# A change to a kernel

A Trainium2 kernel in Tile for eight cores. Each change is traced through the code before it is run; then its result is given, and at the end why.

## The inputs

From the reference program:

~~~python
D_MODEL = 1024
BATCH = 1
SEQ = 1024
DEPTH = 1
DEC_BATCH = 1
DEC_SEQ = 256
PAST_LEN = 128
D_CONV = D_MODEL
CONV_WIDTH = 3
D_MLSTM = D_MODEL
N_MLSTM_HEADS = 4
HEAD_DIM = D_MLSTM // N_MLSTM_HEADS
CHUNK = 128
N_GATE_SLOTS = 4
D_IN = 4 * D_CONV + 5 * D_MLSTM + N_GATE_SLOTS * N_MLSTM_HEADS + 2 * D_MODEL
EPS = 1e-6
NEG_BIG = -1e30
kernel_name = "hybrid_conv_mlstm_bidir_encoder"
_drawn_inputs = setup_float32
def setup_float32(seed: int = 0) -> dict:
    key = jax.random.key(0)
    ks = jax.random.split(key, 20)
    f32 = jnp.float32
    D = D_MODEL
    nrm = lambda k, shape, s: jax.random.normal(k, shape, f32) * s
    forget_base = 3.0 + jnp.linspace(0.0, 3.0, N_MLSTM_HEADS, dtype=f32)
    b_gates = jnp.stack([
        nrm(ks[0], (DEPTH, N_MLSTM_HEADS), 0.1),
        forget_base + nrm(ks[1], (DEPTH, N_MLSTM_HEADS), 0.1),
        nrm(ks[2], (DEPTH, N_MLSTM_HEADS), 0.1),
        forget_base + nrm(ks[3], (DEPTH, N_MLSTM_HEADS), 0.1),
    ], axis=1)
    return {
        "x_prompt": nrm(ks[4], (BATCH, SEQ, D), 1.0),
        "x_sample": nrm(ks[5], (DEC_BATCH, DEC_SEQ, D), 1.0),
        "c_prompt": nrm(ks[6], (BATCH, D), 1.0),
        "c_sample": nrm(ks[7], (DEC_BATCH, D), 1.0),
        "w_ada": nrm(ks[8], (DEPTH, D, 3 * D), 0.1 * D ** -0.5),
        "b_ada": nrm(ks[9], (DEPTH, 3 * D), 0.02),
        "norm_g": 1.0 + nrm(ks[10], (DEPTH, D), 0.02),
        "w_in": nrm(ks[11], (DEPTH, D, D_IN), D ** -0.5),
        "b_gates": b_gates,
        "conv_w": nrm(ks[12], (DEPTH, CONV_WIDTH, D_CONV), CONV_WIDTH ** -0.5),
        "conv_b": nrm(ks[13], (DEPTH, D_CONV), 0.02),
        "mh_norm_g": 1.0 + nrm(ks[14], (DEPTH, D_MLSTM), 0.02),
        "w_proj_conv": nrm(ks[15], (DEPTH, D_CONV, D), D_CONV ** -0.5),
        "w_proj_mlstm": nrm(ks[16], (DEPTH, D_MLSTM, D), D_MLSTM ** -0.5),
        "w_out": nrm(ks[17], (DEPTH, D, D), D ** -0.5),
        "final_norm_g": 1.0 + nrm(ks[18], (D,), 0.02),
    }
def setup_float32(seed=0):
    import zlib
    import numpy as np
    out = dict(_drawn_inputs(seed))
    spreads = {}
    factors = {'b_ada': 6.929,
     'norm_g': 8.0,
     'b_gates': 4.101,
     'conv_b': 172.109,
     'mh_norm_g': 200.0,
     'w_proj_mlstm': 3.117,
     'final_norm_g': 22.149}
    for name, (base, spread) in spreads.items():
        noise = np.random.default_rng([zlib.crc32(name.encode()), seed]).standard_normal(out[name].shape)
        drawn = base * np.exp(spread * noise) if base else spread * noise
        out[name] = jnp.asarray(drawn.astype(out[name].dtype))
    for name, factor in factors.items():
        out[name] = (out[name] * factor).astype(out[name].dtype)
    return out
def setup_inputs():
    return {k: jnp.asarray(v).astype(jnp.bfloat16) for k, v in setup_float32(0).items()}
~~~

## The kernel

This version passes the check below. Parts that the changes do not touch are left out, as marked.

~~~python
import numpy as np
import concourse.bass as bass
import concourse.tile as tile
from concourse import mybir
BF = mybir.dt.bfloat16
F16 = mybir.dt.float16
F32 = mybir.dt.float32
ALU = mybir.AluOpType
ACT = mybir.ActivationFunctionType
AX = mybir.AxisListType
EPS = 1e-6
NEG = -1.0e30
NCH = 12
G8 = [list(range(8))]
ALLAX = ("core_a", "core_b", "hbm")
def input_shard_spec():
    return {
        "w_ada": (None, None, ALLAX),
        "b_ada": (None, ALLAX),
    }
def _tables():
    ident = np.eye(128, dtype=np.float32)
    s = np.arange(128)[:, None]
    t = np.arange(128)[None, :]
    mf = np.where(s <= t, 0.0, NEG).astype(np.float32)
    mb = np.where(s >= t, 0.0, NEG).astype(np.float32)
# ... lines 27 to 30 left out
    core = np.zeros((8, 128, 4), np.float32)
    for p in range(8):
# ... lines 33 to 35 left out
        core[p, :, 3] = 16.0 * (1 - p % 2)
    return const, ident.astype(np.float16), sel, core
def kernel(tc, ins, outs):
    nc = tc.nc
# ... lines 40 to 44 left out
    V, S, PE, GP, SP = nc.vector, nc.scalar, nc.tensor, nc.gpsimd, nc.sync
    x_p, x_s = ins["x_prompt"], ins["x_sample"]
    w_in = ins["w_in"]
    COL = dict(cb=0, cc=1024, cx=2048, cz=3072, q=4096, k=5120, v=6144, o=7168, mz=8192)
    GPRE, GMERGE = 9216, 9232
    with (
        tc.sbuf_pool(name="sb", bufs=1) as sb,
        tc.sbuf_pool(name="wk", bufs=2) as wk,
        tc.psum_pool(name="ps", bufs=1) as ps,
    ):
        def pmm(shape, dt=F32, name="mm"):
            return ps.tile(shape, dt, tag="mm", bufs=6, name=name)
        def ptr(shape, dt=F32, name="tr"):
            return ps.tile(shape, dt, tag="tr", bufs=2, name=name)
        ET = mybir.EngineType
        order = tc.manual_schedule(engines={ET.PE, ET.DVE, ET.Activation, ET.SP, ET.Pool})
        order.__enter__()
        wada = sb.tile([128, 8, 384], BF, name="wada", tag="wadagm")
        cT = sb.tile([128, 2, 8], BF, name="cT")
        S.dma_start(out=cT[:, 0, :], in_=ins["c_prompt"][0, :].rearrange("(p j) -> p j", j=8))
        S.dma_start(out=cT[:, 1, :], in_=ins["c_sample"][0, :].rearrange("(p j) -> p j", j=8))
        badar = sb.tile([1, 384], BF, name="badar")
        SP.dma_start(out=badar[:], in_=ins["b_ada"][:, :])
        ng8 = sb.tile([8, 128], BF, name="ng8")
        SP.dma_start(out=ng8[:], in_=ins["norm_g"][0, :].rearrange("(i p) -> i p", p=128))
        SP.dma_start(out=wada[:], in_=ins["w_ada"][0].rearrange("(p j) c -> p j c", j=8))
        identh = sb.tile([128, 128], F16, name="identh")
        SP.dma_start(out=identh[:], in_=identh_d[:, :])
        def pvec(name, src, n, dt=BF):
            t_ = sb.tile([128, n], dt, name=name)
            GP.dma_start(out=t_[:], in_=src)
            return t_
        wg16 = sb.tile([128, 8, 16], BF, name="wg16")
        GP.dma_start(out=wg16[:], in_=w_in[0, :, GPRE:GPRE + 16].rearrange("(k p) c -> p k c", p=128))
        bg = sb.tile([128, 16], BF, name="bg")
        GP.dma_start(out=bg[:], in_=ins["b_gates"].rearrange("o a b -> o (a b)").to_broadcast([128, 16]))
        pid = nc.partition_id()
# ... lines 82 to 84 left out
        for tb in range(5):
            t_ = sb.tile([128, 1024], BF, name=f"x{tb}", tag=f"x{tb}")
# ... lines 87 to 90 left out
        ss = sb.tile([128, 6], F32, name="ss")
        V.memset(ss[:], 1024.0)
        epsc = sb.tile([128, 1], F32, name="epsc")
        V.memset(epsc[:], EPS)
        vt = sb.tile([128, 5, 257], BF, name="vt")
        V.memset(vt[:, :, 256:257], 1.0)
        onesr = sb.tile([2, 1], F32, name="onesr")
        V.memset(onesr[:], 1.0)
        onesb = sb.tile([128, 1], BF, name="onesb")
        V.memset(onesb[:], 1.0)
        onesr2 = sb.tile([1, 2], BF, name="onesr2")
        V.memset(onesr2[:], 1.0)
        identb = sb.tile([128, 128], BF, name="identb")
        V.tensor_copy(out=identb[:], in_=identh[:])
        ngb = sb.tile([128, 8], F32, name="ngb")
# ... lines 106 to 109 left out
        V.tensor_copy(out=ngb[:], in_=png[:])
# ... lines 111 to 114 left out
        mymod = sb.tile([128, 6], F32, name="mymod")
        modi = V.tensor_copy(out=mymod[:].rearrange("p (i c) -> p i c", c=2), in_=pmod[:])
        allmod = sb.tile([128, 8, 6], F32, name="allmod")
        with tc.collective(replica_groups=G8, shared_outs=[allmod[:]], sems=1) as cc:
            cc.remote_dma_broadcast_einops(allmod[:], mymod[:], remote_sem=cc.sems[0], repeat="R p f -> S p R f")
            cc.wait_inc(cc.sems[0], 16, acquire=[allmod[:]])
        def gated(eng, out, in_):
            i_ = eng.dma_start(out=out, in_=in_)
            tc.add_manual_dep(i_.ins, modi.ins.name, mybir.DependencyInfo(mybir.DependencyClass.Sync, mybir.DependencyReason.DATA), reason="after the modulation send")
            return i_
        def wchunk(name):
            return sb.tile([128, 8, 260], BF, name=name, tag="wch", bufs=NCH)
        def wload(name, src, gate_=False):
            t_ = wchunk(name)
            (gated if gate_ else SP.dma_start)(*((SP,) if gate_ else ()), out=t_[:, :, 0:256], in_=src.rearrange("(k p) c -> p k c", p=128))
            return t_
        def wcols(name, off):
            return wload(name, w_in[0, :, bass.ds(hh * 256 + off, 256)], True)
        wvg = wchunk("wvg")
        gated(SP, wvg[:, :, 0:256], w_in[0, :, bass.ds(hh * 256 + COL["v"], 256)].rearrange("(k p) c -> p k c", p=128))
        wkk = wcols("wk", COL["k"])
        xh = sb.tile([2, 1024], BF, name="xh", tag="xhs")
        gated(SP, xh[0:1, :], x_p[0, bass.ds(512 - rr, 1), :])
        gated(SP, xh[1:2, :], x_s[0, bass.ds(128 - rr, 1), :])
        const = sb.tile([128, 384], F32, name="const")
        gated(SP, const[:], const_d[:, :])
        identf = const[:, 0:128]
        ident2 = identf[0:2, 0:2]
        wq = wcols("wq", COL["q"])
        sel = sb.tile([2, 256], F32, name="sel")
        gated(SP, sel[:], sel_d[:, :])
        u01 = sb.tile([128, 4], F32, name="u01")
        gated(SP, u01[:], core_d[bass.ds(pid, 1), :, :].rearrange("o p c -> (o p) c"))
        wmz = wcols("wmz", COL["mz"])
        wo = wcols("wo", COL["o"])
        wcc = wcols("wcc", COL["cc"])
        wcx = wcols("wcx", COL["cx"])
        wcb = wcols("wcb", COL["cb"])
        wcz = wcols("wcz", COL["cz"])
        cw = sb.tile([128, 2, 3], BF, name="cw")
        for i in range(3):
            gated(GP, cw[:, :, i], ins["conv_w"][0, i, bass.ds(hh * 256, 256)].rearrange("(b p) -> p b", p=128))
        cbias = sb.tile([128, 2], BF, name="cbias")
        gated(GP, cbias[:], ins["conv_b"][0, bass.ds(hh * 256, 256)].rearrange("(b p) -> p b", p=128))
        mhg = sb.tile([128, 2], BF, name="mhg")
        gated(GP, mhg[:], ins["mh_norm_g"][0, bass.ds(hh * 256, 256)].rearrange("(b p) -> p b", p=128))
        fgc = sb.tile([128, 8], BF, name="fgc")
        gated(GP, fgc[:], ins["final_norm_g"].rearrange("(i p) -> p i", p=128))
        xo_p = sb.tile([128, 1024], BF, name="xo_p")
        gated(SP, xo_p[:], x_p[0, bass.ds(rr * 512 + hh * 128, 128), :])
        xo_s = sb.tile([32, 1024], BF, name="xo_s")
        gated(SP, xo_s[:], x_s[0, bass.ds(rr * 128 + hh * 32, 32), :])
        wm = [wload(f"wm{i}", w_in[0, :, GMERGE + 256 * i:GMERGE + 256 * (i + 1)]) for i in range(8)]
        wpm = [wload(f"wpm{i}", ins["w_proj_mlstm"][0, :, 256 * i:256 * (i + 1)]) for i in range(4)]
        wpc = [wload(f"wpc{i}", ins["w_proj_conv"][0, :, 256 * i:256 * (i + 1)]) for i in range(4)]
        wou = [wload(f"wou{i}", ins["w_out"][0, :, 256 * i:256 * (i + 1)]) for i in range(4)]
        mhalf = sb.tile([128, 5], F32, name="mhalf")
        GP.memset(mhalf[:], -0.5)
        rstd = sb.tile([128, 6], F32, name="rstd")
        sqj = sb.tile([128, 1024], BF, name="sqj", tag="sqj")
        sqv = sb.tile([128, 1024], BF, name="sqv", tag="u")
        xn = [None] * 6
        hT = sb.tile([128, 8, 642], F16, name="hT")
        pts = [pmm([128, 4, 128], F16, name="pts") for _ in range(2)]
        ptp = [pmm([128, 2, 512], F16, name="ptp") for _ in range(4)]
        def sumsq(tb):
            np_ = 128 if tb < 5 else 2
            xx = xt[tb] if tb < 5 else xh
            if tb in (1, 3):
                V.scalar_tensor_tensor(out=sqv[0:np_, :], in0=xx[:], scalar=1.0, in1=xx[:], op0=ALU.mult, op1=ALU.mult, accum_out=ss[0:np_, tb:tb + 1])
            else:
                S.activation(out=sqj[0:np_, :], in_=xx[:], func=ACT.Square, accum_out=ss[0:np_, tb:tb + 1])
        def normed(g0, g1, dst):
            S.activation(out=rstd[:, g0:g1], in_=ss[:, g0:g1], func=ACT.Ln, scale=1.0 / 1024, bias=epsc[:, 0:1])
            S.activation(out=rstd[:, g0:g1], in_=rstd[:, g0:g1], func=ACT.Exp, scale=-0.5)
            for tb in range(g0, g1):
                np_ = 128 if tb < 5 else 2
                xx = xt[tb] if tb < 5 else xh
                xn[tb] = xx[:].bitcast(F16)
                V.tensor_scalar(out=xn[tb], in0=xx[:], scalar1=rstd[0:np_, tb:tb + 1], scalar2=None, op0=ALU.mult)
                for k in range(8):
                    PE.transpose(dst(tb, k), xn[tb][:, k * 128:(k + 1) * 128], identh[0:np_, 0:np_])
        for tb in range(5):
            sumsq(tb)
            if tb in (1, 3):
                normed(tb - 1, tb + 1, lambda tb_, k: ptp[k // 2][:, k % 2, tb_ * 128:(tb_ + 1) * 128])
        normed(4, 5, lambda tb_, k: pts[k // 4][:, k % 4, :])
        V.tensor_copy(out=wvg[:, :, 256:260], in_=wg16[:].rearrange("p k (s h) -> p k s h", h=4)[:, :, :, bass.ds(hv, 1)].rearrange("p k s o -> p k (s o)"))
        bg4 = sb.tile([128, 4], F32, name="bg4")
        V.tensor_copy(out=bg4[:], in_=bg[:].rearrange("p (s h) -> p s h", h=4)[:, :, bass.ds(hv, 1)].rearrange("p s o -> p (s o)"))
        modv = allmod[:].rearrange("p r (i c) -> p (r i) c", c=2)
        gs = sb.tile([128, 2, 8], F32, name="gs")
        for c in range(2):
            V.scalar_tensor_tensor(out=gs[:, c, :], in0=modv[:, 8:16, c], scalar=1.0, in1=ngb[:], op0=ALU.add, op1=ALU.mult)
        shp = modv[:, 0:8, :]
        def evict(c, k, a, b, src, on_v):
            if on_v:
                V.tensor_scalar(out=hT[:, k, a:b], in0=src, scalar1=gs[:, c, k:k + 1], scalar2=shp[:, k, c:c + 1], op0=ALU.mult, op1=ALU.add)
            else:
                S.activation(out=hT[:, k, a:b], in_=src, func=ACT.Identity, scale=gs[:, c, k:k + 1], bias=shp[:, k, c:c + 1])
        for k in range(8):
            evict(0, k, 0, 512, ptp[k // 2][:, k % 2, :], k < 5)
        for k in range(8):
            evict(1, k, 512, 640, pts[k // 4][:, k % 4, :], k // 4 == 0)
        gate = sb.tile([128, 2, 8], F32, name="gate")
        V.tensor_copy(out=gate[:].rearrange("p c k -> p k c"), in_=modv[:, 16:24, :])
        pth = ptr([128, 8, 2], F16, name="pth")
        sumsq(5)
        normed(5, 6, lambda tb_, k: pth[:, k, :])
        for c in range(2):
            hal = wk.tile([128, 8], F32, name="hal")
            V.tensor_tensor(out=hal[:], in0=pth[:, :, c], in1=gs[:, c, :], op=ALU.mult)
            V.tensor_tensor(out=hT[:, :, 640 + c], in0=hal[:], in1=shp[:, :, c], op=ALU.add)
        hown = sb.tile([128, 8, 160], F16, name="hown")
        gph = GP.partition_id() // 2
        GP.tensor_copy(out=hown[:, :, 0:128], in_=hT[:, :, bass.ds(gph * 128, 128)])
        GP.tensor_copy(out=hown[:, :, 128:160], in_=hT[:, :, bass.ds(gph * 32 + 512, 32)])
        cwf = sb.tile([128, 2, 3], F32, name="cwf")
        V.tensor_scalar(out=cwf[:], in0=cw[:], scalar1=0.5, scalar2=None, op0=ALU.mult)
        cbf = sb.tile([128, 2], F32, name="cbf")
        V.tensor_scalar(out=cbf[:], in0=cbias[:], scalar1=0.5, scalar2=None, op0=ALU.mult)
        mhf = sb.tile([128, 2], F32, name="mhf")
        V.tensor_scalar(out=mhf[:], in0=mhg[:], scalar1=0.25, scalar2=None, op0=ALU.mult)
        fgf = sb.tile([128, 8], F32, name="fgf")
        V.tensor_copy(out=fgf[:], in_=fgc[:])
        ghalf = sb.tile([128, 2, 8], F32, name="ghalf")
        V.tensor_scalar(out=ghalf[:], in0=gate[:], scalar1=0.5, scalar2=None, op0=ALU.mult)
        order.__exit__(None, None, None)
        order = tc.manual_schedule(engines={ET.PE})
        order.__enter__()
        gt = sb.tile([128, 5, 4], F32, name="gt")
        for tb in range(5):
            pv = pmm([128, 260], name="pv")
            for k in range(8):
                PE.matmul(pv[:], lhsT=hT[:, k, tb * 128:(tb + 1) * 128], rhs=wvg[:, k, :], start=(k == 0), stop=(k == 7))
            S.activation(out=vt[:, tb, 0:256], in_=pv[:, 0:256], func=ACT.Copy)
            V.tensor_tensor(out=gt[:, tb, :], in0=pv[:, 256:260], in1=bg4[:], op=ALU.add)
        lf2 = sb.tile([128, 5, 2], F32, name="lf2")
        i2 = sb.tile([128, 5, 2], F32, name="i2")
        g4 = gt[:].rearrange("p t (d s) -> p t d s", s=2)
        V.tensor_copy(out=i2[:], in_=g4[:, :, :, 0])
        nab = wk.tile([128, 5, 2], F32, name="nab")
        fpre = wk.tile([128, 5, 2], F32, name="fpre")
        V.tensor_copy(out=fpre[:], in_=g4[:, :, :, 1])
        V.scalar_tensor_tensor(out=nab[:], in0=fpre[:], scalar=-1.0, in1=fpre[:], op0=ALU.mult, op1=ALU.min)
        S.activation(out=nab[:], in_=nab[:], func=ACT.Exp)
        S.activation(out=nab[:], in_=nab[:], func=ACT.Ln, bias=1.0)
        V.scalar_tensor_tensor(out=lf2[:], in0=fpre[:], scalar=0.0, in1=nab[:], op0=ALU.min, op1=ALU.subtract)
        def proj_T(w_, blk, a, b, p_):
            for k in range(8):
                PE.matmul(p_[:, 0:b - a], lhsT=w_[:, k, blk * 128:(blk + 1) * 128], rhs=hT[:, k, a:b], start=(k == 0), stop=(k == 7))
        CH = ((0, 320), (320, 640))
        zm = sb.tile([128, 2, 640], BF, name="zm", tag="x4")
        def gates_block(blk):
            for a, b in CH:
                pz = pmm([128, 320], name="pz")
                proj_T(wmz, blk, a, b, pz)
                tz = wk.tile([128, 320], F32, name="tz", tag="tz")
                S.activation(out=tz[:], in_=pz[:], func=ACT.Tanh, scale=0.5)
                V.scalar_tensor_tensor(out=tz[:], in0=tz[:], scalar=1.0, in1=pz[:], op0=ALU.add, op1=ALU.mult)
                po = pmm([128, 320], name="po")
                proj_T(wo, blk, a, b, po)
                to = wk.tile([128, 320], F32, name="to", tag="yb")
                S.activation(out=to[:], in_=po[:], func=ACT.Tanh, scale=0.5)
                V.scalar_tensor_tensor(out=zm[:, blk, a:b], in0=to[:], scalar=1.0, in1=tz[:], op0=ALU.add, op1=ALU.mult)
        ytmp = sb.tile([128, 4, 2560], BF, name="ytmp", tag="big2")
        y8c, y8m = (ytmp[:, i, :].rearrange("p (s f) -> p s f", s=8) for i in range(2))
        yac, yam = (ytmp[:, 2 + i, :].rearrange("p (s f) -> p s f", s=8) for i in range(2))
        yc, ym = (v_.rearrange("p (h r) (b t) -> p h r b t", r=2, b=2)[:, :, 0] for v_ in (y8c, y8m))
        def conv_u(blk):
            u = sb.tile([128, 644], F32, name=f"u{blk}", tag="u")
            for a, b in ((0, 321), (321, 642)):
                pc = pmm([128, 321], name="pc")
                proj_T(wcc, blk, a, b, pc)
                ccs = wk.tile([128, 321], F32, name="ccs")
# ... lines 290 to 294 left out
                else:
                    V.tensor_tensor(out=u[:, 322:513], in0=ccs[:, 0:191], in1=px[:, 0:191], op=ALU.mult)
                    V.tensor_tensor(out=u[:, 515:643], in0=ccs[:, 191:319], in1=px[:, 191:319], op=ALU.mult)
                    hv2 = wk.tile([128, 2], F32, name="hv2")
# ... lines 299 to 303 left out
            y = sb.tile([128, 642], F32, name=f"yconv{blk}")
# ... lines 305 to 308 left out
        def conv_y(blk, y):
            for a, b, ya in ((0, 512, 0), (512, 640, 514)):
# ... lines 311 to 313 left out
                yb = wk.tile([128, 512], F32, name="yb", tag="yb")
# ... lines 315 to 317 left out
                tz = wk.tile([128, 512], F32, name="tcz", tag="tz")
# ... lines 319 to 322 left out
        kT = sb.tile([128, 2, 640], F16, name="kT")
        qT = sb.tile([128, 2, 640], F16, name="qT")
        CH = ((0, 320), (320, 640))
        for blk in range(2):
# ... lines 327 to 330 left out
        LF = sb.tile([2, 640], F32, name="LF", tag="r0")
        II = sb.tile([2, 640], F32, name="II", tag="r1")
        for src, dst in ((lf2, LF), (i2, II)):
# ... lines 334 to 340 left out
        Bd = [sb.tile([2, 640], F32, name=f"Bd{d}", tag=f"r{2+d}") for d in range(2)]
        Md = [sb.tile([2, 640], F32, name=f"Md{d}") for d in range(2)]
        Ad = [LF, II]
        SEQ = ((0, 512), (512, 640))
        def dsl(t_, a, b, d):
            v_ = t_[:, a:b]
            return v_ if d == 0 else v_[:, ::-1]
# ... lines 348 to 353 left out
        for blk in range(2):
# ... lines 355 to 359 left out
        for tb in range(5):
# ... lines 361 to 363 left out
        bcol = sb.tile([128, 5, 2], F32, name="bcol")
        mcol = sb.tile([128, 5, 2], F32, name="mcol")
# ... lines 366 to 368 left out
        ib = sb.tile([128, 5, 2], F32, name="ib")
        V.tensor_tensor(out=ib[:], in0=i2[:], in1=bcol[:], op=ALU.subtract)
# ... lines 371 to 376 left out
        bL = sb.tile([128, 2, 2], F32, name="bL")
        mE = sb.tile([128, 2, 2], F32, name="mE")
        V.tensor_copy(out=bL[:], in_=pend[:, :, :, 0])
        V.tensor_tensor(out=mE[:], in0=pend[:, :, :, 1], in1=bL[:], op=ALU.max)
        mEb = sb.tile([128, 2], BF, name="mEb")
        mEs = sb.tile([128, 2], F32, name="mEs")
        V.tensor_scalar(out=mEs[:], in0=mE[:, :, 0], scalar1=u01[:, 1:2], scalar2=None, op0=ALU.mult)
        V.scalar_tensor_tensor(out=mEs[:], in0=mE[:, :, 1], scalar=u01[:, 0:1], in1=mEs[:], op0=ALU.mult, op1=ALU.add)
        V.tensor_copy(out=mEb[:], in_=mEs[:])
        bLs = sb.tile([128, 2], F32, name="bLs")
        V.tensor_scalar(out=bLs[:], in0=bL[:, :, 0], scalar1=u01[:, 1:2], scalar2=None, op0=ALU.mult)
        V.scalar_tensor_tensor(out=bLs[:], in0=bL[:, :, 1], scalar=u01[:, 0:1], in1=bLs[:], op0=ALU.mult, op1=ALU.add)
        V.tensor_tensor(out=bLs[:], in0=bLs[:], in1=mEb[:], op=ALU.subtract)
        ibs = sb.tile([128, 5], F32, name="ibs")
        V.tensor_scalar(out=ibs[:], in0=ib[:, :, 0], scalar1=u01[:, 1:2], scalar2=None, op0=ALU.mult)
        V.scalar_tensor_tensor(out=ibs[:], in0=ib[:, :, 1], scalar=u01[:, 0:1], in1=ibs[:], op0=ALU.mult, op1=ALU.add)
        wst = sb.tile([128, 5], F32, name="wst")
        S.activation(out=wst[:, 0:4], in_=ibs[:, 0:4], func=ACT.Exp, bias=bLs[:, 0:1])
        S.activation(out=wst[:, 4:5], in_=ibs[:, 4:5], func=ACT.Exp, bias=bLs[:, 1:2])
        gates_block(0)
        kt = sb.tile([128, 5, 256], F16, name="kt", tag="x0")
        vw = sb.tile([128, 5, 257], F16, name="vw", tag="x1")
        for tb in range(5):
# ... lines 400 to 404 left out
        NST = 2 * 2 * 257 + 2
        mystate = sb.tile([128, NST], F16, name="mystate")
# ... lines 407 to 413 left out
        V.tensor_copy(out=mystate[:, NST - 2:NST].bitcast(BF), in_=mEb[:])
        allst = sb.tile([128, 8, NST], F16, name="allst", tag="big")
        with tc.collective(replica_groups=G8, shared_outs=[allst[:]], sems=1) as cc:
            cc.remote_dma_broadcast_einops(allst[:], mystate[:], remote_sem=cc.sems[0], repeat="R p f -> S p R f")
            cc.wait_inc(cc.sems[0], 16, acquire=[allst[:]])
        Abc = [sb.tile([128, 640], F32, name=f"Abc{d}", tag=f"x{2+d}") for d in range(2)]
        for d in range(2):
# ... lines 421 to 425 left out
        for sj in range(5):
# ... lines 427 to 430 left out
            for d in range(2):
# ... lines 432 to 437 left out
                D = sb.tile([128, hi - lo], BF, name=f"D{sj}_{d}")
                dg = wk.tile([128, 128], F32, name="dg", bufs=3)
# ... lines 440 to 446 left out
                W_ = D
# ... lines 448 to 452 left out
        pst_t = sb.tile([128, NST], F16, name="pst_t")
        gpid = GP.partition_id()
        GP.tensor_copy(out=pst_t[:], in_=allst[:].rearrange("p (h r) f -> p h r f", r=2)[:, bass.ds(gpid // 2, 1), bass.ds(1 - gpid % 2, 1), :].rearrange("p a o f -> p (a o f)"))
        mrec = sb.tile([128, 2], F32, name="mrec")
        V.tensor_copy(out=mrec[:], in_=pst_t[:, NST - 2:NST].bitcast(BF))
        mt = sb.tile([128, 2, 5], F32, name="mt")
        fac = sb.tile([128, 2, 5], F32, name="fac")
        pfac = sb.tile([128, 2, 5], F32, name="pfac")
        emm = sb.tile([128, 2, 5], F32, name="emm")
        for d in range(2):
            mp = sb.tile([128, 2], F32, name=f"mp{d}")
            V.tensor_scalar(out=mp[:], in0=mrec[:], scalar1=u01[:, d:d + 1], scalar2=None, op0=ALU.mult)
            bp = sb.tile([128, 5], F32, name=f"bp{d}")
# ... lines 466 to 470 left out
        S.activation(out=fac[:], in_=fac[:], func=ACT.Exp)
        S.activation(out=pfac[:], in_=pfac[:], func=ACT.Exp)
        S.activation(out=emm[:], in_=mt[:], func=ACT.Exp, scale=-1.0)
        for d in range(2):
            V.tensor_scalar(out=pfac[:, d, :], in0=pfac[:, d, :], scalar1=u01[:, 2 + d:3 + d], scalar2=None, op0=ALU.mult)
        pden = ptr([128, 5, 3], name="pden")
        def fbp(tb, c0, c1, oF, oB, oP):
            for d, o_ in ((0, oF), (1, oB)):
                js = [4] if tb == 4 else [j for j in range(4) if (j <= tb if d == 0 else j >= tb)]
                for n_, j in enumerate(js):
                    W_, lo = Wd[j, d]
                    PE.matmul(o_, lhsT=W_[:, tb * 128 - lo:(tb + 1) * 128 - lo], rhs=vt[:, j, c0:c1], start=(n_ == 0), stop=(n_ == len(js) - 1))
            for blk in range(2):
                b_ = ((0 if tb < 4 else 1) * 2 + blk) * 257
                PE.matmul(oP, lhsT=qT[:, blk, tb * 128:(tb + 1) * 128], rhs=pst_t[:, b_ + c0:b_ + c1], start=(blk == 0), stop=(blk == 1))
        for tb in range(5):
            fbp(tb, 256, 257, pden[:, tb, 0:1], pden[:, tb, 1:2], pden[:, tb, 2:3])
        dsb = sb.tile([128, 3, 5], F32, name="dsb")
        V.tensor_copy(out=dsb[:].rearrange("p x t -> p t x"), in_=pden[:])
        dn = sb.tile([128, 2, 5], F32, name="dn")
        rd = sb.tile([128, 2, 5], F32, name="rd")
        cf = sb.tile([128, 3, 5], F32, name="cf")
        V.tensor_tensor(out=dn[:], in0=dsb[:, 0:2, :], in1=fac[:], op=ALU.mult)
        V.tensor_tensor(out=rd[:], in0=dsb[:, 2:3, :].to_broadcast([128, 2, 5]), in1=pfac[:], op=ALU.mult)
        V.tensor_tensor(out=dn[:], in0=dn[:], in1=rd[:], op=ALU.add)
        V.scalar_tensor_tensor(out=rd[:], in0=dn[:], scalar=-1.0, in1=emm[:], op0=ALU.mult, op1=ALU.max)
        V.tensor_tensor(out=dn[:], in0=dn[:], in1=rd[:], op=ALU.max)
        V.reciprocal(out=rd[:], in_=dn[:])
        V.tensor_tensor(out=cf[:, 0:2, :], in0=rd[:], in1=fac[:], op=ALU.mult)
        V.tensor_tensor(out=rd[:], in0=rd[:], in1=pfac[:], op=ALU.mult)
        V.tensor_tensor(out=cf[:, 2, :], in0=rd[:, 0, :], in1=rd[:, 1, :], op=ALU.add)
        hss = sb.tile([128, 5], F32, name="hss")
        hms = []
        for tb in range(5):
            pFB = pmm([128, 2, 256], name="pFB")
            pP = pmm([128, 256], name="pP")
            fbp(tb, 0, 256, pFB[:, 0, :], pFB[:, 1, :], pP[:])
            hm = sb.tile([128, 256], F32, name=f"hm{tb}")
            S.activation(out=hm[:], in_=pFB[:, 0, :], func=ACT.Copy, scale=cf[:, 0, tb:tb + 1])
            V.scalar_tensor_tensor(out=hm[:], in0=pFB[:, 1, :], scalar=cf[:, 1, tb:tb + 1], in1=hm[:], op0=ALU.mult, op1=ALU.add)
            V.scalar_tensor_tensor(out=hm[:], in0=pP[:], scalar=cf[:, 2, tb:tb + 1], in1=hm[:], op0=ALU.mult, op1=ALU.add)
            hj = wk.tile([128, 256], F32, name="hj")
            S.activation(out=hj[:], in_=hm[:], func=ACT.Square, accum_out=hss[:, tb:tb + 1])
            hms.append(hm)
        y1 = conv_u(1)
        hrs = sb.tile([128, 5], F32, name="hrs")
        V.tensor_scalar(out=hss[:], in0=hss[:], scalar1=1.0 / 256, scalar2=EPS, op0=ALU.mult, op1=ALU.add)
        GP.tensor_tensor(out=hrs[:], in0=hss[:], in1=mhalf[:], op=ALU.pow)
        conv_y(1, y1)
        xoT = sb.tile([128, 8, 160], BF, name="xoT", tag="r0b")
        for k2 in range(2):
            pxo = pmm([128, 4, 160], BF, name="pxo")
            for k in range(4):
                kk = k2 * 4 + k
                PE.transpose(pxo[:, k, 0:128], xo_p[:, kk * 128:(kk + 1) * 128], identb[:])
                PE.transpose(pxo[:, k, 128:160], xo_s[:, kk * 128:(kk + 1) * 128], identb[0:32, 0:32])
            S.activation(out=xoT[:, k2 * 4:k2 * 4 + 4, :], in_=pxo[:], func=ACT.Copy)
        for tb in range(5):
            hb = wk.tile([128, 256], BF, name="hb")
            S.activation(out=hb[:], in_=hms[tb][:], func=ACT.Copy, scale=hrs[:, tb:tb + 1])
            pt = ptr([128, 2, 128], BF, name="pht")
            for blk in range(2):
                PE.transpose(pt[:, blk, :], hb[:, blk * 128:(blk + 1) * 128], identb[:])
                if tb < 4:
                    V.scalar_tensor_tensor(out=ym[:, tb, blk, 0:128], in0=pt[:, blk, :], scalar=mhf[:, blk:blk + 1], in1=zm[:, blk, tb * 128:(tb + 1) * 128], op0=ALU.mult, op1=ALU.mult)
                else:
                    V.scalar_tensor_tensor(out=ym[:, :, blk, 128:160], in0=pt[:, blk, :].rearrange("p (h t) -> p h t", h=4), scalar=mhf[:, blk:blk + 1], in1=zm[:, blk, 512:640].rearrange("p (h t) -> p h t", h=4), op0=ALU.mult, op1=ALU.mult)
        def a2a(y8, ya, name):
            yv = y8.rearrange("p (h r) f -> p h r f", r=2)
            GP.tensor_copy(out=yv[:, :, 1, :], in_=yv[:, :, 0, :])
            with tc.collective(replica_groups=G8, shared_outs=[ya], sems=1) as cc:
                cc.remote_dma_broadcast_einops(ya, y8, remote_sem=cc.sems[0], rearrange="R p S f -> S p R f")
                cc.wait_inc(cc.sems[0], 16, acquire=[ya])
            yk = sb.tile([128, 4, 2, 160], BF, name=name + "k", tag="r0" if name == "ym" else "r1")
            gr = GP.partition_id() % 2
            GP.tensor_copy(out=yk[:].rearrange("p h b t -> p h (b t)"), in_=ya.rearrange("p (h r) f -> p h r f", r=2)[:, :, bass.ds(gr, 1), :].rearrange("p h o f -> p h (o f)"))
            return yk
        ymk = a2a(y8m, yam, "ym")
        yck = a2a(y8c, yac, "yc")
        gm = sb.tile([128, 16, 160], BF, name="gm", tag="wadagm")
        for m0 in range(0, 16, 3):
            nm = min(3, 16 - m0)
            pg = pmm([128, 3, 160], name="pg")
            for m in range(nm):
                for k in range(8):
                    PE.matmul(pg[:, m, :], lhsT=wm[(m0 + m) // 2][:, k, (m0 + m) % 2 * 128:(m0 + m) % 2 * 128 + 128], rhs=hown[:, k, :], start=(k == 0), stop=(k == 7))
            S.activation(out=gm[:, m0:m0 + nm, :], in_=pg[:, 0:nm, :], func=ACT.Tanh, scale=0.5)
        mg = sb.tile([128, 8, 160], BF, name="mg", tag="r2")
        for m0 in range(0, 8, 3):
            nm = min(3, 8 - m0)
            acc = wk.tile([128, 3, 160], F32, name="acc", tag="tz")
            acc2 = wk.tile([128, 3, 160], F32, name="acc2", tag="yb")
            for y_, w_, g0, dst in ((ymk, wpm, 8, acc), (yck, wpc, 0, acc2)):
                pp = pmm([128, 3, 160], name="pp")
                for m in range(nm):
                    for k in range(8):
                        PE.matmul(pp[:, m, :], lhsT=w_[(m0 + m) // 2][:, k, (m0 + m) % 2 * 128:(m0 + m) % 2 * 128 + 128], rhs=y_[:, k // 2, k % 2, :], start=(k == 0), stop=(k == 7))
                V.scalar_tensor_tensor(out=dst[:, 0:nm, :], in0=gm[:, g0 + m0:g0 + m0 + nm, :], scalar=1.0, in1=pp[:, 0:nm, :], op0=ALU.add, op1=ALU.mult)
            V.tensor_tensor(out=mg[:, m0:m0 + nm, :], in0=acc[:, 0:nm, :], in1=acc2[:, 0:nm, :], op=ALU.add)
        tc.keep_in_program_order(S.preload_act_table_set("natural_log_exp_and_others"))
        ptO = [pmm([128, 512], BF, name="ptO") for _ in range(2)]
        ptS = pmm([32, 1024], BF, name="ptS")
        pss = ptr([128, 1], name="pss")
        pss2 = ptr([32, 1], name="pss2")
        stats = []
        def tail_pe(m):
            sq, rfg = stats[m]
            PE.matmul(pss[:], lhsT=sq[:, 0:128], rhs=onesb[:], start=(m == 0), stop=(m == 7))
            PE.matmul(pss2[:], lhsT=sq[:, 128:160], rhs=onesb[:], start=(m == 0), stop=(m == 7))
            PE.transpose(ptO[m // 4][:, (m % 4) * 128:(m % 4) * 128 + 128], rfg[:, 0:128], identb[:])
            PE.transpose(ptS[:, m * 128:(m + 1) * 128], rfg[:, 128:160], identb[:])
        for m in range(8):
            po = pmm([128, 160], name="pout")
            for k in range(8):
                PE.matmul(po[:], lhsT=wou[m // 2][:, k, (m % 2) * 128:(m % 2) * 128 + 128], rhs=mg[:, k, :], start=(k == 0), stop=(k == 7))
            res = wk.tile([128, 160], F32, name="res", bufs=3)
            V.scalar_tensor_tensor(out=res[:, 0:128], in0=po[:, 0:128], scalar=ghalf[:, 0, m:m + 1], in1=xoT[:, m, 0:128], op0=ALU.mult, op1=ALU.add)
            V.scalar_tensor_tensor(out=res[:, 128:160], in0=po[:, 128:160], scalar=ghalf[:, 1, m:m + 1], in1=xoT[:, m, 128:160], op0=ALU.mult, op1=ALU.add)
            sq = wk.tile([128, 160], BF, name="sq", bufs=3)
            S.activation(out=sq[:], in_=res[:], func=ACT.Square)
            rfg = wk.tile([128, 160], BF, name="rfg", bufs=3)
            V.tensor_scalar(out=rfg[:], in0=res[:], scalar1=fgf[:, m:m + 1], scalar2=None, op0=ALU.mult)
            stats.append((sq, rfg))
            if m > 0:
                tail_pe(m - 1)
        tail_pe(7)
        frr = sb.tile([128, 2], F32, name="frr")
        S.activation(out=frr[:, 0:1], in_=pss[:], func=ACT.Ln, scale=1.0 / 1024, bias=epsc[:, 0:1])
        S.activation(out=frr[:, 0:1], in_=frr[:, 0:1], func=ACT.Exp, scale=-0.5)
        S.activation(out=frr[0:32, 1:2], in_=pss2[:], func=ACT.Ln, scale=1.0 / 1024, bias=epsc[0:32, 0:1])
        S.activation(out=frr[0:32, 1:2], in_=frr[0:32, 1:2], func=ACT.Exp, scale=-0.5)
        obp = [sb.tile([128, 512], BF, name=f"obp{q}") for q in range(2)]
        obs = sb.tile([32, 1024], BF, name="obs")
        os_all = sb.tile([32, 8, 1024], BF, name="os_all", tag="big")
        op_all = sb.tile([128, 2, 8, 512], BF, name="op_all", tag="big2")
        opq = [op_all[:, q] for q in range(2)]
        V.tensor_scalar(out=obp[0][:], in0=ptO[0][:], scalar1=frr[:, 0:1], scalar2=None, op0=ALU.mult)
        S.activation(out=obp[1][:], in_=ptO[1][:], func=ACT.Copy, scale=frr[:, 0:1])
        V.tensor_scalar(out=obs[:], in0=ptS[:], scalar1=frr[0:32, 1:2], scalar2=None, op0=ALU.mult)
        with tc.collective(replica_groups=G8, shared_outs=[op_all[:], os_all[:]], sems=3) as cc:
            for n_, (src, dst) in enumerate(((obp[0], opq[0]), (obp[1], opq[1]), (obs, os_all[:]))):
                cc.remote_dma_broadcast_einops(dst, src[:], remote_sem=cc.sems[n_], repeat="R p f -> S p R f")
            for n_, dst in enumerate((opq[0], opq[1], os_all[:])):
                cc.wait_inc(cc.sems[n_], 16, acquire=[dst])
        dp = outs[0][0].rearrange("(r h p) d -> p h r d", r=2, h=4)
        ds_ = outs[1][0].rearrange("(r h p) d -> p h r d", r=2, h=4)
        for q in range(2):
            for r_ in range(2):
                eng = SP if r_ == 0 else S
                eng.dma_start(out=dp[:, :, r_, q * 512:(q + 1) * 512], in_=opq[q].rearrange("p (h r) d -> p h r d", r=2)[:, :, r_, :])
        for r_ in range(2):
            eng = SP if r_ == 0 else S
            eng.dma_start(out=ds_[:, :, r_, :], in_=os_all[:].rearrange("p (h r) d -> p h r d", r=2)[:, :, r_, :])
        order.__exit__(None, None, None)
~~~

## The check

Each version is built for the chip and then run in the instruction-level simulator with its race detector on. The run must end, and the outputs must be finite and agree with the reference within bounds. A version can fail by a data race, a semaphore race, a deadlock, NaN or inf, wrong values, a read of memory that it has not written, or a refusal by the build. The simulator fills memory that was never written with NaN and refuses most reads of bytes that still belong to an earlier tile. Tile gives a tile its slot at its first write; tiles of one tag take their slots in the order in which the code first writes them, while other ready work may be reordered; a deadlock over slots is found when the kernel is built. The race detector takes semaphore waits and drains, with what follows from them, as order. Queue order serves between TensorE's matmuls and transposes, except in the row-tile case below; on another engine it does not order a compute instruction's write after an earlier compute instruction's read, whatever the distance. It also counts as data races, when nothing orders them, two engines on one PSUM bank and 32-partition quadrant, reads included; two matmuls from different row tiles of one tiling mode into one bank and quadrant; and two Pool instructions in which different Q7 cores both read or both write the same 16 partitions, the cores being counted from each operand's start partition. A wait on an engine's compute instruction covers its earlier compute instructions. Most reads of SBUF or PSUM bytes last written under another tensor's name are refused, padding included.

## Change 1, to the kernel above

~~~diff
--- before.py
+++ after.py
@@ -2,6 +2,7 @@
 import concourse.bass as bass
 import concourse.tile as tile
 from concourse import mybir
+from concourse.replica_groups import get_cc_xor_peer_info
 BF = mybir.dt.bfloat16
 F16 = mybir.dt.float16
 F32 = mybir.dt.float32
@@ -194,11 +195,20 @@
                 V.tensor_scalar(out=xn[tb], in0=xx[:], scalar1=rstd[0:np_, tb:tb + 1], scalar2=None, op0=ALU.mult)
                 for k in range(8):
                     PE.transpose(dst(tb, k), xn[tb][:, k * 128:(k + 1) * 128], identh[0:np_, 0:np_])
-        for tb in range(5):
-            sumsq(tb)
-            if tb in (1, 3):
-                normed(tb - 1, tb + 1, lambda tb_, k: ptp[k // 2][:, k % 2, tb_ * 128:(tb_ + 1) * 128])
-        normed(4, 5, lambda tb_, k: pts[k // 4][:, k % 4, :])
+        warm = ptr([128, 512], name="warm")
+        def warmup(n):
+            for _ in range(n):
+                PE.matmul(warm[:], lhsT=identh[:], rhs=xn[0][:, 0:512], start=True, stop=True)
+        dstp = lambda tb_, k: ptp[k // 2][:, k % 2, tb_ * 128:(tb_ + 1) * 128]
+        sumsq(0)
+        sumsq(1)
+        normed(0, 2, dstp)
+        warmup(2)
+        sumsq(2)
+        sumsq(3)
+        sumsq(4)
+        normed(2, 5, lambda tb_, k: dstp(tb_, k) if tb_ < 4 else pts[k // 4][:, k % 4, :])
+        warmup(5)
         V.tensor_copy(out=wvg[:, :, 256:260], in_=wg16[:].rearrange("p k (s h) -> p k s h", h=4)[:, :, :, bass.ds(hv, 1)].rearrange("p k s o -> p k (s o)"))
         bg4 = sb.tile([128, 4], F32, name="bg4")
         V.tensor_copy(out=bg4[:], in_=bg[:].rearrange("p (s h) -> p s h", h=4)[:, :, bass.ds(hv, 1)].rearrange("p s o -> p (s o)"))
@@ -213,7 +223,7 @@
             else:
                 S.activation(out=hT[:, k, a:b], in_=src, func=ACT.Identity, scale=gs[:, c, k:k + 1], bias=shp[:, k, c:c + 1])
         for k in range(8):
-            evict(0, k, 0, 512, ptp[k // 2][:, k % 2, :], k < 5)
+            evict(0, k, 0, 512, ptp[k // 2][:, k % 2, :], k < 4)
         for k in range(8):
             evict(1, k, 512, 640, pts[k // 4][:, k % 4, :], k // 4 == 0)
         gate = sb.tile([128, 2, 8], F32, name="gate")
@@ -525,16 +535,6 @@
                 PE.transpose(pxo[:, k, 0:128], xo_p[:, kk * 128:(kk + 1) * 128], identb[:])
                 PE.transpose(pxo[:, k, 128:160], xo_s[:, kk * 128:(kk + 1) * 128], identb[0:32, 0:32])
             S.activation(out=xoT[:, k2 * 4:k2 * 4 + 4, :], in_=pxo[:], func=ACT.Copy)
-        for tb in range(5):
-            hb = wk.tile([128, 256], BF, name="hb")
-            S.activation(out=hb[:], in_=hms[tb][:], func=ACT.Copy, scale=hrs[:, tb:tb + 1])
-            pt = ptr([128, 2, 128], BF, name="pht")
-            for blk in range(2):
-                PE.transpose(pt[:, blk, :], hb[:, blk * 128:(blk + 1) * 128], identb[:])
-                if tb < 4:
-                    V.scalar_tensor_tensor(out=ym[:, tb, blk, 0:128], in0=pt[:, blk, :], scalar=mhf[:, blk:blk + 1], in1=zm[:, blk, tb * 128:(tb + 1) * 128], op0=ALU.mult, op1=ALU.mult)
-                else:
-                    V.scalar_tensor_tensor(out=ym[:, :, blk, 128:160], in0=pt[:, blk, :].rearrange("p (h t) -> p h t", h=4), scalar=mhf[:, blk:blk + 1], in1=zm[:, blk, 512:640].rearrange("p (h t) -> p h t", h=4), op0=ALU.mult, op1=ALU.mult)
         def a2a(y8, ya, name):
             yv = y8.rearrange("p (h r) f -> p h r f", r=2)
             GP.tensor_copy(out=yv[:, :, 1, :], in_=yv[:, :, 0, :])
@@ -545,80 +545,100 @@
             gr = GP.partition_id() % 2
             GP.tensor_copy(out=yk[:].rearrange("p h b t -> p h (b t)"), in_=ya.rearrange("p (h r) f -> p h r f", r=2)[:, :, bass.ds(gr, 1), :].rearrange("p h o f -> p h (o f)"))
             return yk
-        ymk = a2a(y8m, yam, "ym")
+        def ym_part():
+            for tb in range(5):
+                hb = wk.tile([128, 256], BF, name="hb")
+                S.activation(out=hb[:], in_=hms[tb][:], func=ACT.Copy, scale=hrs[:, tb:tb + 1])
+                pt = ptr([128, 2, 128], BF, name="pht")
+                for blk in range(2):
+                    PE.transpose(pt[:, blk, :], hb[:, blk * 128:(blk + 1) * 128], identb[:])
+                    if tb < 4:
+                        V.scalar_tensor_tensor(out=ym[:, tb, blk, 0:128], in0=pt[:, blk, :], scalar=mhf[:, blk:blk + 1], in1=zm[:, blk, tb * 128:(tb + 1) * 128], op0=ALU.mult, op1=ALU.mult)
+                    else:
+                        V.scalar_tensor_tensor(out=ym[:, :, blk, 128:160], in0=pt[:, blk, :].rearrange("p (h t) -> p h t", h=4), scalar=mhf[:, blk:blk + 1], in1=zm[:, blk, 512:640].rearrange("p (h t) -> p h t", h=4), op0=ALU.mult, op1=ALU.mult)
         yck = a2a(y8c, yac, "yc")
         gm = sb.tile([128, 16, 160], BF, name="gm", tag="wadagm")
         for m0 in range(0, 16, 3):
+            if m0 == 6:
+                ym_part()
+                ymk = a2a(y8m, yam, "ym")
             nm = min(3, 16 - m0)
             pg = pmm([128, 3, 160], name="pg")
             for m in range(nm):
                 for k in range(8):
                     PE.matmul(pg[:, m, :], lhsT=wm[(m0 + m) // 2][:, k, (m0 + m) % 2 * 128:(m0 + m) % 2 * 128 + 128], rhs=hown[:, k, :], start=(k == 0), stop=(k == 7))
             S.activation(out=gm[:, m0:m0 + nm, :], in_=pg[:, 0:nm, :], func=ACT.Tanh, scale=0.5)
-        mg = sb.tile([128, 8, 160], BF, name="mg", tag="r2")
-        for m0 in range(0, 8, 3):
-            nm = min(3, 8 - m0)
-            acc = wk.tile([128, 3, 160], F32, name="acc", tag="tz")
-            acc2 = wk.tile([128, 3, 160], F32, name="acc2", tag="yb")
-            for y_, w_, g0, dst in ((ymk, wpm, 8, acc), (yck, wpc, 0, acc2)):
-                pp = pmm([128, 3, 160], name="pp")
-                for m in range(nm):
-                    for k in range(8):
-                        PE.matmul(pp[:, m, :], lhsT=w_[(m0 + m) // 2][:, k, (m0 + m) % 2 * 128:(m0 + m) % 2 * 128 + 128], rhs=y_[:, k // 2, k % 2, :], start=(k == 0), stop=(k == 7))
-                V.scalar_tensor_tensor(out=dst[:, 0:nm, :], in0=gm[:, g0 + m0:g0 + m0 + nm, :], scalar=1.0, in1=pp[:, 0:nm, :], op0=ALU.add, op1=ALU.mult)
-            V.tensor_tensor(out=mg[:, m0:m0 + nm, :], in0=acc[:, 0:nm, :], in1=acc2[:, 0:nm, :], op=ALU.add)
         tc.keep_in_program_order(S.preload_act_table_set("natural_log_exp_and_others"))
-        ptO = [pmm([128, 512], BF, name="ptO") for _ in range(2)]
-        ptS = pmm([32, 1024], BF, name="ptS")
-        pss = ptr([128, 1], name="pss")
-        pss2 = ptr([32, 1], name="pss2")
-        stats = []
-        def tail_pe(m):
-            sq, rfg = stats[m]
-            PE.matmul(pss[:], lhsT=sq[:, 0:128], rhs=onesb[:], start=(m == 0), stop=(m == 7))
-            PE.matmul(pss2[:], lhsT=sq[:, 128:160], rhs=onesb[:], start=(m == 0), stop=(m == 7))
-            PE.transpose(ptO[m // 4][:, (m % 4) * 128:(m % 4) * 128 + 128], rfg[:, 0:128], identb[:])
-            PE.transpose(ptS[:, m * 128:(m + 1) * 128], rfg[:, 128:160], identb[:])
-        for m in range(8):
-            po = pmm([128, 160], name="pout")
-            for k in range(8):
-                PE.matmul(po[:], lhsT=wou[m // 2][:, k, (m % 2) * 128:(m % 2) * 128 + 128], rhs=mg[:, k, :], start=(k == 0), stop=(k == 7))
-            res = wk.tile([128, 160], F32, name="res", bufs=3)
-            V.scalar_tensor_tensor(out=res[:, 0:128], in0=po[:, 0:128], scalar=ghalf[:, 0, m:m + 1], in1=xoT[:, m, 0:128], op0=ALU.mult, op1=ALU.add)
-            V.scalar_tensor_tensor(out=res[:, 128:160], in0=po[:, 128:160], scalar=ghalf[:, 1, m:m + 1], in1=xoT[:, m, 128:160], op0=ALU.mult, op1=ALU.add)
-            sq = wk.tile([128, 160], BF, name="sq", bufs=3)
-            S.activation(out=sq[:], in_=res[:], func=ACT.Square)
-            rfg = wk.tile([128, 160], BF, name="rfg", bufs=3)
-            V.tensor_scalar(out=rfg[:], in0=res[:], scalar1=fgf[:, m:m + 1], scalar2=None, op0=ALU.mult)
-            stats.append((sq, rfg))
-            if m > 0:
-                tail_pe(m - 1)
-        tail_pe(7)
-        frr = sb.tile([128, 2], F32, name="frr")
-        S.activation(out=frr[:, 0:1], in_=pss[:], func=ACT.Ln, scale=1.0 / 1024, bias=epsc[:, 0:1])
-        S.activation(out=frr[:, 0:1], in_=frr[:, 0:1], func=ACT.Exp, scale=-0.5)
-        S.activation(out=frr[0:32, 1:2], in_=pss2[:], func=ACT.Ln, scale=1.0 / 1024, bias=epsc[0:32, 0:1])
-        S.activation(out=frr[0:32, 1:2], in_=frr[0:32, 1:2], func=ACT.Exp, scale=-0.5)
-        obp = [sb.tile([128, 512], BF, name=f"obp{q}") for q in range(2)]
-        obs = sb.tile([32, 1024], BF, name="obs")
-        os_all = sb.tile([32, 8, 1024], BF, name="os_all", tag="big")
-        op_all = sb.tile([128, 2, 8, 512], BF, name="op_all", tag="big2")
-        opq = [op_all[:, q] for q in range(2)]
-        V.tensor_scalar(out=obp[0][:], in0=ptO[0][:], scalar1=frr[:, 0:1], scalar2=None, op0=ALU.mult)
-        S.activation(out=obp[1][:], in_=ptO[1][:], func=ACT.Copy, scale=frr[:, 0:1])
-        V.tensor_scalar(out=obs[:], in0=ptS[:], scalar1=frr[0:32, 1:2], scalar2=None, op0=ALU.mult)
-        with tc.collective(replica_groups=G8, shared_outs=[op_all[:], os_all[:]], sems=3) as cc:
-            for n_, (src, dst) in enumerate(((obp[0], opq[0]), (obp[1], opq[1]), (obs, os_all[:]))):
-                cc.remote_dma_broadcast_einops(dst, src[:], remote_sem=cc.sems[n_], repeat="R p f -> S p R f")
-            for n_, dst in enumerate((opq[0], opq[1], os_all[:])):
-                cc.wait_inc(cc.sems[n_], 16, acquire=[dst])
         dp = outs[0][0].rearrange("(r h p) d -> p h r d", r=2, h=4)
         ds_ = outs[1][0].rearrange("(r h p) d -> p h r d", r=2, h=4)
-        for q in range(2):
-            for r_ in range(2):
-                eng = SP if r_ == 0 else S
-                eng.dma_start(out=dp[:, :, r_, q * 512:(q + 1) * 512], in_=opq[q].rearrange("p (h r) d -> p h r d", r=2)[:, :, r_, :])
-        for r_ in range(2):
-            eng = SP if r_ == 0 else S
-            eng.dma_start(out=ds_[:, :, r_, :], in_=os_all[:].rearrange("p (h r) d -> p h r d", r=2)[:, :, r_, :])
+        NT = 80
+        def merge(pc):
+            ts = slice(pc * NT, (pc + 1) * NT)
+            mg = sb.tile([128, 8, NT], BF, name=f"mg{pc}", tag=f"r{2 + pc}")
+            for m0 in (0, 4):
+                acc = wk.tile([128, 4, NT], F32, name="acc", tag="tz")
+                acc2 = wk.tile([128, 4, NT], F32, name="acc2", tag="yb")
+                for y_, w_, g0, dst in ((yck, wpc, 0, acc2), (ymk, wpm, 8, acc)):
+                    pp = pmm([128, 4, NT], name="pp")
+                    for m in range(4):
+                        for k in range(8):
+                            PE.matmul(pp[:, m, :], lhsT=w_[(m0 + m) // 2][:, k, (m0 + m) % 2 * 128:(m0 + m) % 2 * 128 + 128], rhs=y_[:, k // 2, k % 2, ts], start=(k == 0), stop=(k == 7))
+                    V.scalar_tensor_tensor(out=dst[:], in0=gm[:, g0 + m0:g0 + m0 + 4, ts], scalar=1.0, in1=pp[:], op0=ALU.add, op1=ALU.mult)
+                V.tensor_tensor(out=mg[:, m0:m0 + 4, :], in0=acc[:], in1=acc2[:], op=ALU.add)
+            return mg
+        def project(pc, mg):
+            ptO = [pmm([NT, 512], BF, name="ptO") for _ in range(2)]
+            pss = ptr([NT, 1], name="pss")
+            stats = []
+            def tail_pe(m):
+                sq, rfg = stats[m]
+                PE.matmul(pss[:], lhsT=sq[:], rhs=onesb[:], start=(m == 0), stop=(m == 7))
+                PE.transpose(ptO[m // 4][:, (m % 4) * 128:(m % 4) * 128 + 128], rfg[:], identb[:])
+            for m in range(8):
+                po = pmm([128, NT], name="pout")
+                for k in range(8):
+                    PE.matmul(po[:], lhsT=wou[m // 2][:, k, (m % 2) * 128:(m % 2) * 128 + 128], rhs=mg[:, k, :], start=(k == 0), stop=(k == 7))
+                res = wk.tile([128, NT], F32, name="res", bufs=4)
+                for c, a, b in (((0, 0, 80),) if pc == 0 else ((0, 0, 48), (1, 48, 80))):
+                    V.scalar_tensor_tensor(out=res[:, a:b], in0=po[:, a:b], scalar=ghalf[:, c, m:m + 1], in1=xoT[:, m, pc * NT + a:pc * NT + b], op0=ALU.mult, op1=ALU.add)
+                sq = wk.tile([128, NT], BF, name="sq", bufs=4)
+                S.activation(out=sq[:], in_=res[:], func=ACT.Square)
+                rfg = wk.tile([128, NT], BF, name="rfg", bufs=4)
+                if m % 2 == 0:
+                    S.activation(out=rfg[:], in_=res[:], func=ACT.Copy, scale=fgf[:, m:m + 1])
+                else:
+                    V.tensor_scalar(out=rfg[:], in0=res[:], scalar1=fgf[:, m:m + 1], scalar2=None, op0=ALU.mult)
+                stats.append((sq, rfg))
+                if m > 1:
+                    tail_pe(m - 2)
+            tail_pe(6)
+            tail_pe(7)
+            frr = sb.tile([NT, 1], F32, name=f"frr{pc}")
+            S.activation(out=frr[:], in_=pss[:], func=ACT.Ln, scale=1.0 / 1024, bias=epsc[0:NT, 0:1])
+            S.activation(out=frr[:], in_=frr[:], func=ACT.Exp, scale=-0.5)
+            ob = sb.tile([NT, 1024], BF, name=f"ob{pc}")
+            V.tensor_scalar(out=ob[:, 0:512], in0=ptO[0][:], scalar1=frr[:, 0:1], scalar2=None, op0=ALU.mult)
+            S.activation(out=ob[:, 512:1024], in_=ptO[1][:], func=ACT.Copy, scale=frr[:, 0:1])
+            return ob
+        def gather(pc, ob):
+            oall = sb.tile([NT, 8, 1024], BF, name=f"oall{pc}", tag=("big", "big2")[pc])
+            ov = oall[:].rearrange("p (h r) d -> p h r d", r=2)
+            segs = ((dp, 0, 80, 0),) if pc == 0 else ((dp, 80, 128, 0), (ds_, 0, 32, 48))
+            with tc.collective(replica_groups=G8, shared_outs=[oall[:]], sems=1) as cc:
+                for arm in tc.SwitchCoreId(engines=[ET.Pool, ET.SP] + ([ET.Activation] if pc else []), n=128):
+                    rank = arm.logical % 8
+                    if rank:
+                        peer = get_cc_xor_peer_info(arm.logical, rank, node_id_4=arm.node_id_4)
+                        cc.remote_dma(oall[:, rank], ob[:], remote_sem=cc.sems[0], pid=peer.peer_pid, routing_id=peer.peer_routing_id, dma_engine_mask=peer.peer_dma_mask)
+                    else:
+                        cc.wait_entry_barrier(synchronizes=[oall[:]])
+                        total = sum(get_cc_xor_peer_info(arm.logical + q, q, node_id_4=arm.node_id_4).peer_dma_mask.bit_count() for q in range(1, 8))
+                        cc.wait_inc(cc.sems[0], total, acquire=[oall[:]])
+                        for d_, a, b, p0 in segs:
+                            SP.dma_start(out=d_[a:b, 0, 0, :], in_=ob[p0:p0 + b - a, :])
+                        for d_, a, b, p0 in segs:
+                            SP.dma_start(out=d_[a:b, 1:4, 0, :], in_=ov[p0:p0 + b - a, 1:4, 0, :])
+                            (S if pc else SP).dma_start(out=d_[a:b, :, 1, :], in_=ov[p0:p0 + b - a, :, 1, :])
+        for pc in range(2):
+            gather(pc, project(pc, merge(pc)))
         order.__exit__(None, None, None)
~~~

### Trace

1. Hunks in order.
 - Import of `get_cc_xor_peer_info`.
 - Norm prologue: new PSUM tile `warm` (tag "tr"), 2 and 5 dummy matmuls, groups now (0,2) and (2,5).
 - `evict` of c=0: VectorE takes k<4 instead of k<5.
 - The ym block becomes `ym_part`, run with its a2a at `m0 == 6` of the gm loop; the yc exchange goes first.
 - Merge and projection: two pieces of 80 tokens; tags r2/r3, tz, yb, mm, tr; `res`, `sq`, `rfg` with 4 buffers.
 - Final exchange: three broadcasts become two gathers into `oall0`/`oall1` (tags big, big2) under `tc.SwitchCoreId`, one semaphore each; only rank 0 stores outputs.

2. Does `warm` read legal, written bytes? `lhsT=identh[:]` is F16 [128,128]; `rhs=xn[0][:, 0:512]` is the F16 view of `x0`, written by `normed(0, 2, dstp)` before `warmup(2)`. The output is [128,512] F32, exactly 2048 bytes, one bank. Each matmul has `start=True, stop=True`, and the values are finite. No instruction reads `warm`. TensorE's seven writes to that bank are in order; the Trainium skill's PSUM page says matmuls start and complete in program order. Closed.

3. Can `warm` block a "tr" slot? There are two slots. Whichever earlier tiles hold them (some lines there are left out), `png` and `pmod` are drained by `V.tensor_copy` into `ngb` and `mymod`, ahead of `warm` in program order. `pth` is next, and `warm` is released after the second warmup, which precedes it. No cycle.

4. Regrouped norms. First trip: `ss[:,0:2]` filled by ScalarE (0) and VectorE (1). Then `sumsq(2)`, `(3)`, `(4)` fill columns 2 to 4 before `normed(2,5)` reads `ss[:, 2:5]`. The lambda sends tb=2,3 to `ptp[k//2][:, k%2, 256:512]` and tb=4 to `pts`. `sumsq(4)` reads `x4` before it is overwritten in place by its F16 form, and `sumsq` for 2 and 3 likewise. Six mm banks are in use, as the printed allocation gives. `evict` now splits exactly at a bank: VectorE on ptp[0], ptp[1]; ScalarE on ptp[2], ptp[3]. That removes the shared bank of k=4 and k=5.

5. Moved ym: is `ymk` used before it exists? The gm loop visits m0 = 0,3,6,9,12,15; at 6 `ym_part()` and the a2a run, and `merge` reads `ymk` later. `hrs`, `mhf`, `zm`, `identb` all precede. The pht tiles take one "tr" bank each, in the tag's two slots; `pden` was drained into `dsb`. `yck` and `ymk` have separate tags r1 and r0. The two exchanges use disjoint parts of `ytmp` (`y8c`/`yac` parts 0 and 2, `y8m`/`yam` parts 1 and 3). Conv writers are partly left out, but `conv_y(1, y1)` still precedes.

6. Could weight slots now cycle? Tag wch has 12 slots: nine chunks, then wm (10 to 17), wpm (18 to 21), wpc (22 to 25), wou (26 to 29). In rotation wpc takes wm0 to wm3 and wou takes wm4 to wm7. All are freed by the gm loop, whose only inserted waits concern hm/zm data and a Pool exchange; the gm matmuls do not read `ymk`. No cycle.

7. Merge and project shapes. `pp` [128,4,80] F32 is 1280 bytes, one bank; its four groups are sequential, so a `start` clearing bits harms no open group. m0 = 0 and 4 cover 8. `gm[:, 8+4:16, ts]` ends at 16. Piece 0: tokens 0..79, all prompt. Piece 1: a,b = (0,48) reads xoT 80..127 with c=0; (48,80) reads 128..159 with c=1. Correct. Transpose: `rfg` [128,80] with `identb` gives [80,128], four per `ptO` of 1024 bytes per partition. All slot widths are even, so pairs align.

8. Accumulation and buffers. `pss` has its own bank, so transposes clear bits only in the `ptO` banks. At m=0,1 no tail; m=2 runs tail 0; m=7 runs tail 5; then 6 and 7. Live `sq`/`rfg` at m: m-2, m-1, m, three of four. mm: two `ptO` plus `pout` tiles that VectorE drains, within six. VectorE reads ptO[0], ScalarE ptO[1], different banks. `frr` [80,1] is written fully by ScalarE from `pss` [80,1].

9. Space. `oall` is 8·1024·2 = 16384 bytes; big already holds 1030·8·2 = 16480, and big2 20480. `ob0`+`ob1` replace `obp`, `obs` at 4096 bytes each way. `mg` pieces, 1280 bytes, fit r2/r3 at 2560. wk shrinks: `res` 4·320 = 1280 against 3·640 = 1920. Fits.

10. Do the XOR slots scramble the ranks? For core with rank r, the peer is r XOR r = 0, so every nonzero rank sends to core 0, into `oall[:, rank]` on core 0. The slot is the sender's own rank, matching `(h r)` with rank = 2h+r. Not scrambled.

11. Slot 0 is never written on core 0. The reads are `ov[..., 1:4, 0, :]` (slots 2,4,6) and `ov[..., :, 1, :]` (1,3,5,7); block (0,0) comes from `ob`. No unwritten byte is read. Rows: piece 0 writes 0..79, piece 1 writes 80..127 of dp and 0..31 of ds_. Complete and disjoint. Partition start 48 is only a DMA operand.

12. Does the count match? `total` sums mask bits for `(arm.logical + q, q)`, q=1..7, the same call each sender makes because adding q to a multiple of 8 gives that sender's index. One wait per semaphore, met only by all seven sends. `acquire=[oall[:]]` puts the SP and ScalarE stores after it.

13. Is core 0's reused memory overwritten early? Big earlier held `allst`, big2 held `ytmp`. Core 0 runs `wait_entry_barrier(synchronizes=[oall[:]])`, and `shared_outs` declares the tile. Senders show no explicit barrier line; how `remote_dma` takes it is not printed, so no fault is shown. `ob` differs per piece, so a pending send is not overwritten.

14. Do other cores' outputs matter? Ranks 1 to 7 store nothing, where the earlier version stored everywhere. The printed check does not state which core's copy is compared; this is the main uncertainty, and it would end as unwritten data.

15. Weighing: arithmetic, slots, banks and counts close. The riskiest access is the remote write into `oall` on core 0; `wait_inc(cc.sems[0], total, ...)` puts core 0's reads of it behind the arrivals. Remaining doubts are the entry protocol and root-only outputs. A pass is the forecast.

Verdict before the run: it passes the check (chance of passing: 70 in 100).

### Result

The version failed with a semaphore race.

~~~text
concourse.bass_interp.WorkerRaceCondition: Worker process crashed during simulation: 1 (exit code 1), 4 (exit code 1)
Worker 1 raised bass_rust.SemaphoreRace: core 2 (I-2239) increments semaphore 255:monotonic_255 from 80 to 82 and is ordered neither after Pool (I-1754)'s wait for it >= 80 nor after core 0 (I-1747) (incremented it to 66), core 2 (I-1747) (incremented it to 68), core 7 (I-1747) (incremented it to 70), core 6 (I-1747) (incremented it to 72), core 1 (I-1747) (incremented it to 74), core 4 (I-1747) (incremented it to 76), core 5 (I-1747) (incremented it to 78), core 3 (I-1747) (incremented it to 80), which that wait counted: on hardware it may land first and be what that wait saw instead.
(The other workers' errors are in this exception's `raised`, and on stderr.)
~~~

## Trying a fix

Semaphore 255 takes 2 from each of 8 cores per collective: 80 is five collectives, so I-1747 is likely the entry signal of `gather` for piece 0 and I-2239 core 2's for piece 1. The change opens the second collective behind one in which only core 0 receives data. Core 2 hears nothing from the receiving core (core 0, from the worker number) after that core's Pool wait I-1754, and its own entry wait does not show that the signals sent to other cores landed. Its next signal may therefore fill the 80. An all-to-all exchange supplied that order before. A repair needs such an exchange, or no entry after a gather. One collective carrying both gathers, last in the kernel, supplies the latter without extra traffic.

~~~diff
--- before.py
+++ after.py
@@ -621,24 +621,26 @@
             S.activation(out=ob[:, 512:1024], in_=ptO[1][:], func=ACT.Copy, scale=frr[:, 0:1])
             return ob
-        def gather(pc, ob):
-            oall = sb.tile([NT, 8, 1024], BF, name=f"oall{pc}", tag=("big", "big2")[pc])
-            ov = oall[:].rearrange("p (h r) d -> p h r d", r=2)
-            segs = ((dp, 0, 80, 0),) if pc == 0 else ((dp, 80, 128, 0), (ds_, 0, 32, 48))
-            with tc.collective(replica_groups=G8, shared_outs=[oall[:]], sems=1) as cc:
-                for arm in tc.SwitchCoreId(engines=[ET.Pool, ET.SP] + ([ET.Activation] if pc else []), n=128):
+        def gather(obs):
+            oalls = [sb.tile([NT, 8, 1024], BF, name=f"oall{pc}", tag=("big", "big2")[pc]) for pc in range(2)]
+            segs = (((dp, 0, 80, 0),), ((dp, 80, 128, 0), (ds_, 0, 32, 48)))
+            with tc.collective(replica_groups=G8, shared_outs=[oalls[0][:], oalls[1][:]], sems=2) as cc:
+                for arm in tc.SwitchCoreId(engines=[ET.Pool, ET.SP, ET.Activation], n=128):
                     rank = arm.logical % 8
                     if rank:
                         peer = get_cc_xor_peer_info(arm.logical, rank, node_id_4=arm.node_id_4)
-                        cc.remote_dma(oall[:, rank], ob[:], remote_sem=cc.sems[0], pid=peer.peer_pid, routing_id=peer.peer_routing_id, dma_engine_mask=peer.peer_dma_mask)
+                        for pc in range(2):
+                            cc.remote_dma(oalls[pc][:, rank], obs[pc][:], remote_sem=cc.sems[pc], pid=peer.peer_pid, routing_id=peer.peer_routing_id, dma_engine_mask=peer.peer_dma_mask)
                     else:
-                        cc.wait_entry_barrier(synchronizes=[oall[:]])
+                        cc.wait_entry_barrier(synchronizes=[oalls[0][:], oalls[1][:]])
                         total = sum(get_cc_xor_peer_info(arm.logical + q, q, node_id_4=arm.node_id_4).peer_dma_mask.bit_count() for q in range(1, 8))
-                        cc.wait_inc(cc.sems[0], total, acquire=[oall[:]])
-                        for d_, a, b, p0 in segs:
-                            SP.dma_start(out=d_[a:b, 0, 0, :], in_=ob[p0:p0 + b - a, :])
-                        for d_, a, b, p0 in segs:
-                            SP.dma_start(out=d_[a:b, 1:4, 0, :], in_=ov[p0:p0 + b - a, 1:4, 0, :])
-                            (S if pc else SP).dma_start(out=d_[a:b, :, 1, :], in_=ov[p0:p0 + b - a, :, 1, :])
-        for pc in range(2):
-            gather(pc, project(pc, merge(pc)))
+                        for pc in range(2):
+                            cc.wait_inc(cc.sems[pc], total, acquire=[oalls[pc][:]])
+                        for pc in range(2):
+                            ov = oalls[pc][:].rearrange("p (h r) d -> p h r d", r=2)
+                            for d_, a, b, p0 in segs[pc]:
+                                SP.dma_start(out=d_[a:b, 0, 0, :], in_=obs[pc][p0:p0 + b - a, :])
+                            for d_, a, b, p0 in segs[pc]:
+                                SP.dma_start(out=d_[a:b, 1:4, 0, :], in_=ov[p0:p0 + b - a, 1:4, 0, :])
+                                (S if pc else SP).dma_start(out=d_[a:b, :, 1, :], in_=ov[p0:p0 + b - a, :, 1, :])
+        gather([project(pc, merge(pc)) for pc in range(2)])
         order.__exit__(None, None, None)
~~~

No entry signal follows the gather, so nothing can raise semaphore 255 past 80 while a core still waits. Each piece keeps its own semaphore, slot and count, and the SBUF tiles are the same ones. The entry signal now covers both `oall0` and `oall1`, and the send of piece 0 now stands in the code after the projection of piece 1. A fault hidden so far, above all in outputs stored by core 0 alone or in the arms, is the remaining risk; a pass is more likely. Chance of passing: 77 in 100.

The patched version passed the check.

The pass confirms that a single entry round for both gathers removes the race, and that outputs stored by core 0 alone are accepted; the patched version was not run on a chip. The patch gives up the separate collective for piece 0, whose send now stands in the code after the projection of piece 1. The two repairs named before the patch are not the only ones: any other order of each core's next entry signal after the other cores' waits, or after the increments which those waits counted, would serve as well. The run does not test the numbering of I-1747 and I-2239, which rests partly on left-out lines.

## Why change 1 failed

The rule is the detector's: another core's increment that a `>=` wait did not count must be ordered after that wait, or after all the increments which it counted. Before the change the last exchange was all-to-all and opened no further entry round behind it, and the earlier exchanges gave every core data from every other. A gather to core 0 gives the seven senders no such data, so it must not stand before another entry that raises the same semaphore unless something else supplies that order.

On a chip harm is not shown by the printed lines or the message; only the checker objects.

The trace in hindsight. Step 13 went wrong. It asked only about early overwriting, and closed on "Senders show no explicit barrier line; how `remote_dma` takes it is not printed, so no fault is shown." It treated the entry protocol of each `gather` alone and never set the two collectives side by side. Step 12's "One wait per semaphore, met only by all seven sends" covered `cc.sems[0]` and left out the entry signals.

The code showed the asymmetry: `cc.wait_inc(...)` stands only in the `else` arm, so seven cores acquire nothing between piece 0 and piece 1.

Step 12 is also loose that `acquire` puts the stores after the count: of these stores it orders only those that read `oall`, so the store from `ob` is not held, harmlessly. Step 14's doubt about root-only outputs is answered by the patched version, which stores the same way and passes.

To carry over. When an all-to-all exchange becomes a gather to one core, and two such collectives follow each other, check what orders each core's entry signal for the second after every core's wait for the first, or after the increments which that wait counted. The cores that receive nothing are the first to look at.
